# A change to a kernel

A Trainium2 kernel in Tile. Each change is traced through the code before it is run; then its result is given, and at the end why.

## The reference

~~~python
import jax, jax.numpy as jnp
from jax import lax
import numpy as np
D_MODEL = 1024
BATCH = 1
SEQ = 1024
DEPTH = 1
ATT_HEAD_DIM = 64
ATT_HEADS = (D_MODEL // 2) // ATT_HEAD_DIM
ATT_W = ATT_HEADS * ATT_HEAD_DIM
IDX_HEADS = 4
IDX_DIM = 64
TOPK_MAX = 256
Q_BLOCK = 128
HG_KDIM = 128
HG_VDIM = 128
HG_HEADS = (D_MODEL // 2) // HG_VDIM
HG_W = HG_HEADS * HG_VDIM
HG_CHUNK = 64
MIX_W = ATT_W + HG_W
D_FF = 4 * D_MODEL
ROPE_THETA = 10000.0
ALPHA = (2.0 * DEPTH) ** 0.25
BETA = (8.0 * DEPTH) ** -0.25
LN_EPS = 1e-5
RMS_EPS = 1e-6
SPLIT_SIZES = (ATT_W, ATT_W, ATT_W,
               IDX_HEADS * IDX_DIM, IDX_DIM, IDX_HEADS,
               HG_HEADS * HG_KDIM, HG_HEADS * HG_KDIM,
               HG_W, HG_W)
N_IN_COLS = sum(SPLIT_SIZES)
kernel_name = "hymba_dsa_hgrn2_deepnorm"
def _split_points():
    pts, acc = [], 0
    for s in SPLIT_SIZES[:-1]:
        acc += s
        pts.append(acc)
    return pts
def layer_norm(x, g, b):
    xf = x.astype(jnp.float32)
    mu = jnp.mean(xf, axis=-1, keepdims=True)
    var = jnp.mean(jnp.square(xf - mu), axis=-1, keepdims=True)
    y = (xf - mu) * lax.rsqrt(var + LN_EPS) * g.astype(jnp.float32) + b.astype(jnp.float32)
    return y.astype(x.dtype)
def rope(x, pos):
    half = x.shape[-1] // 2
    inv = jnp.power(ROPE_THETA, -jnp.arange(half, dtype=jnp.float32) / half)
    ang = pos[:, None] * inv[None, :]
    cos = jnp.cos(ang)[None, :, None, :]
    sin = jnp.sin(ang)[None, :, None, :]
    xf = x.astype(jnp.float32)
    x1, x2 = xf[..., :half], xf[..., half:]
    return jnp.concatenate([x1 * cos - x2 * sin, x2 * cos + x1 * sin], axis=-1).astype(x.dtype)
def dsa_attention(q, k, v, iq, ik, iw):
    B, S, H, D = q.shape
    topk = min(TOPK_MAX, S // 4)
    n_blocks = S // Q_BLOCK
    kpos = jnp.arange(S, dtype=jnp.int32)
    bidx = jnp.arange(B, dtype=jnp.int32)[:, None, None]
    scale = D ** -0.5
    def block(i):
        start = i * Q_BLOCK
        qb = lax.dynamic_slice_in_dim(q, start, Q_BLOCK, axis=1)
        iqb = lax.dynamic_slice_in_dim(iq, start, Q_BLOCK, axis=1)
        iwb = lax.dynamic_slice_in_dim(iw, start, Q_BLOCK, axis=1)
        qpos = start + jnp.arange(Q_BLOCK, dtype=jnp.int32)
        logits = jnp.einsum('bqhd,bsd->bqhs', iqb, ik).astype(jnp.float32)
        score = jnp.einsum('bqh,bqhs->bqs', iwb.astype(jnp.float32), jax.nn.relu(logits))
        causal = kpos[None, :] <= qpos[:, None]
        score = jnp.where(causal[None], score, -jnp.inf)
        _, idx = lax.top_k(score, topk)
        valid = idx <= qpos[None, :, None]
        ks = k[bidx, idx]
        vs = v[bidx, idx]
        s = jnp.einsum('bqhd,bqkhd->bhqk', qb, ks).astype(jnp.float32) * scale
        s = jnp.where(valid[:, None], s, -jnp.inf)
        p = jax.nn.softmax(s, axis=-1).astype(v.dtype)
        return jnp.einsum('bhqk,bqkhd->bqhd', p, vs)
    out = lax.map(block, jnp.arange(n_blocks, dtype=jnp.int32))
    return out.transpose(1, 0, 2, 3, 4).reshape(B, S, H * D)
def hgrn2(q, f_logit, inp, gate, lb, norm_g):
    B, S, Hh, K = q.shape
    V = inp.shape[-1]
    C = HG_CHUNK
    N = S // C
    f = lb[None, None] + (1.0 - lb[None, None]) * jax.nn.sigmoid(f_logit.astype(jnp.float32))
    logf = jnp.log(f)
    kk = 1.0 - f
    def chunks(a):
        return a.reshape(B, N, C, Hh, a.shape[-1]).transpose(1, 0, 3, 2, 4)
    qc, kc, vc, lc = chunks(q.astype(jnp.float32)), chunks(kk), chunks(inp.astype(jnp.float32)), chunks(logf)
    tri = jnp.arange(C)[:, None] >= jnp.arange(C)[None, :]
    def step(state, xs):
        qh, kh, vh, lh = xs
        b = jnp.cumsum(lh, axis=-2)
        o_inter = jnp.einsum('bhck,bhkv->bhcv', qh * jnp.exp(b), state)
        diff = b[:, :, :, None, :] - b[:, :, None, :, :]
        decay = jnp.exp(jnp.where(tri[None, None, :, :, None], diff, -jnp.inf))
        a = jnp.einsum('bhtk,bhtsk,bhsk->bhts', qh, decay, kh)
        o = o_inter + jnp.einsum('bhts,bhsv->bhtv', a, vh)
        b_last = b[:, :, -1:, :]
        new_state = jnp.exp(b_last[:, :, 0, :])[..., None] * state + \
            jnp.einsum('bhsk,bhsv->bhkv', kh * jnp.exp(b_last - b), vh)
        return new_state, o
    s0 = jnp.zeros((B, Hh, K, V), jnp.float32)
    _, o = lax.scan(step, s0, (qc, kc, vc, lc))
    o = o.transpose(1, 0, 3, 2, 4).reshape(B, S, Hh, V)
    o = o * lax.rsqrt(jnp.mean(jnp.square(o), axis=-1, keepdims=True) + RMS_EPS) * norm_g.astype(jnp.float32)
    o = o * jax.nn.silu(gate.astype(jnp.float32))
    return o.reshape(B, S, Hh * V).astype(inp.dtype)
def setup_inputs(seed: int = 0) -> dict:
    key = jax.random.key(seed)
    ks = jax.random.split(key, 12)
    f32 = jnp.float32
    x = jax.random.normal(ks[0], (BATCH, SEQ, D_MODEL), f32)
    w_in = jax.random.normal(ks[1], (DEPTH, D_MODEL, N_IN_COLS), f32) * D_MODEL ** -0.5
    w_o = jax.random.normal(ks[2], (DEPTH, MIX_W, D_MODEL), f32) * (MIX_W ** -0.5 * BETA)
    lb_logits = jax.random.normal(ks[3], (DEPTH + 1, HG_HEADS, HG_KDIM), f32) * 0.5
    hg_norm_g = 1.0 + 0.02 * jax.random.normal(ks[4], (DEPTH, HG_HEADS, HG_VDIM), f32)
    ln1_g = 1.0 + 0.02 * jax.random.normal(ks[5], (DEPTH, D_MODEL), f32)
    ln1_b = 0.02 * jax.random.normal(ks[6], (DEPTH, D_MODEL), f32)
    w_up = jax.random.normal(ks[7], (DEPTH, D_MODEL, D_FF), f32) * D_MODEL ** -0.5
    w_down = jax.random.normal(ks[8], (DEPTH, D_FF, D_MODEL), f32) * (D_FF ** -0.5 * BETA)
    ln2_g = 1.0 + 0.02 * jax.random.normal(ks[9], (DEPTH, D_MODEL), f32)
    ln2_b = 0.02 * jax.random.normal(ks[10], (DEPTH, D_MODEL), f32)
    return {"x": x, "w_in": w_in, "w_o": w_o, "lb_logits": lb_logits, "hg_norm_g": hg_norm_g,
            "ln1_g": ln1_g, "ln1_b": ln1_b, "w_up": w_up, "w_down": w_down,
            "ln2_g": ln2_g, "ln2_b": ln2_b}
def reference(x, w_in, w_o, lb_logits, hg_norm_g, ln1_g, ln1_b, w_up, w_down, ln2_g, ln2_b):
    B, S, _ = x.shape
    pos = jnp.arange(S, dtype=jnp.float32)
    lower_bounds = jnp.cumsum(jax.nn.softmax(lb_logits.astype(jnp.float32), axis=0), axis=0)
    idx_w_scale = (IDX_HEADS ** -0.5) * (IDX_DIM ** -0.5)
    for l in range(DEPTH):
        proj = x @ w_in[l]
        q, k, v, iq, ik, iw, hq, hf, hi, hg = jnp.split(proj, _split_points(), axis=-1)
        q = rope(q.reshape(B, S, ATT_HEADS, ATT_HEAD_DIM), pos)
        k = rope(k.reshape(B, S, ATT_HEADS, ATT_HEAD_DIM), pos)
        v = v.reshape(B, S, ATT_HEADS, ATT_HEAD_DIM)
        iq = rope(iq.reshape(B, S, IDX_HEADS, IDX_DIM), pos)
        ik = rope(ik.reshape(B, S, 1, IDX_DIM), pos)[:, :, 0, :]
        att = dsa_attention(q, k, v, iq, ik, iw * idx_w_scale)
        hgo = hgrn2(hq.reshape(B, S, HG_HEADS, HG_KDIM),
                    hf.reshape(B, S, HG_HEADS, HG_KDIM),
                    hi.reshape(B, S, HG_HEADS, HG_VDIM),
                    hg.reshape(B, S, HG_HEADS, HG_VDIM),
                    lower_bounds[l], hg_norm_g[l])
        mix = jnp.concatenate([att, hgo], axis=-1) @ w_o[l]
        x = layer_norm(ALPHA * x + mix, ln1_g[l], ln1_b[l])
        h = jnp.square(jax.nn.relu(x @ w_up[l])) @ w_down[l]
        x = layer_norm(ALPHA * x + h, ln2_g[l], ln2_b[l])
    return x
_drawn_inputs = setup_inputs
def setup_inputs(seed=0):
    import zlib
    import numpy as np
    out = dict(_drawn_inputs(seed))
    spreads = {}
    factors = {}
    for name, (base, spread) in spreads.items():
        noise = np.random.default_rng([zlib.crc32(name.encode()), seed]).standard_normal(out[name].shape)
        drawn = base * np.exp(spread * noise) if base else spread * noise
        out[name] = __import__('jax').numpy.asarray(drawn.astype(out[name].dtype))
    for name, factor in factors.items():
        out[name] = (out[name] * factor).astype(out[name].dtype)
    return out
~~~

## The kernel

This version passes the check below.

~~~python
from contextlib import ExitStack
import concourse.bass as bass
import concourse.tile as tile
from concourse import mybir
from concourse._compat import with_exitstack
F32 = mybir.dt.float32
F32R = mybir.dt.float32r
I32 = mybir.dt.int32
U8 = mybir.dt.uint8
F16 = mybir.dt.float16
AF = mybir.ActivationFunctionType
OP = mybir.AluOpType
AX = mybir.AxisListType
PSUM = bass.MemoryType.PSUM
DRAM = bass.MemoryType.DRAM
S = 1024
DM = 1024
P = 128
NT = S // P
NK = DM // P
H = 8
HD = 64
IH = 4
GH = 4
DFF = 4096
TOPK = 256
ALPHA = 2.0 ** 0.25
LN_EPS = 1e-5
RMS_EPS = 1e-6
NEG = -1.0e30
OUTCAST = -3.0e38
CQ, CK, CV, CI, CHQ, CHF, CHI, CHG = 0, 512, 1024, 1536, 1860, 2372, 2884, 3396
NI = 324
@with_exitstack
def layer(ctx, tc, x, w_in, w_o, lb_logits, hg_norm_g, ln1_g, ln1_b, w_up, w_down, ln2_g, ln2_b,
          rope_tab, ident_c, causal_c, level_c, out, probe=None):
    nc = tc.nc
    PE, ACT, DVE, POOL = nc.tensor, nc.scalar, nc.vector, nc.gpsimd
    def dma(dst, src):
        return nc.sync.dma_start(dst, src)
    def rows(ap, c0, c1, k0, nk):
        return ap[k0 * P:(k0 + nk) * P, c0:c1].rearrange("(a p) n -> p a n", p=P)
    def spread(ap, n):
        return bass.AP(tensor=ap.tensor, offset=ap.offset, ap=[[0, P], [1, n]])
    w_in, w_o, w_up, w_down, x = w_in[0], w_o[0], w_up[0], w_down[0], x[0]
    out = out[0]
    base = ctx.enter_context(tc.tile_pool(name="base", bufs=1))
    psum = ctx.enter_context(tc.tile_pool(name="psum", bufs=1, space=PSUM))
    dram = ctx.enter_context(tc.tile_pool(name="dram", bufs=1, space=DRAM))
    def bank(tag, bufs, shape=(P, 512), name="ps"):
        return psum.tile(list(shape), F32, name=name, tag=tag, bufs=bufs)
    def mm_bank(shape=(P, 512)):
        return bank("mm", 4, shape)
    def tr_bank(shape=(P, 4, P)):
        return bank("tr", 2, shape)
    def ou_bank(shape=(P, 512)):
        return bank("ou", 2, shape)
    ident = base.tile([P, P], F32, name="ident")
    dma(ident, ident_c)
    def xt_tile():
        return base.tile([P, 4, NK, P], F32R, name="xt", tag="xt", bufs=4)
    def split_out(hi, lo, src, eng=None):
        ACT.activation(hi, src, AF.Copy)
        (eng or DVE).tensor_tensor(lo, src, hi.bitcast(F32), op=OP.subtract)
    lo_count = [0]
    def weight(srcs, shape, pool_every=2):
        raw = base.tile([P] + shape, F32, name="wraw", tag="wraw", bufs=3)
        off = 0
        for s in srcs:
            n = s.shape[-1]
            if len(shape) == 2:
                dma(raw[:, :, off:off + n], s)
            else:
                dma(raw[:, off:off + n], s)
            off += n
        w = base.tile([P, 2] + shape, F32R, name="w", tag="w", bufs=5)
        lo_count[0] += 1
        split_out(w[:, 0], w[:, 1], raw, POOL if pool_every and lo_count[0] % pool_every == 0 else DVE)
        return w
    def mm3(ps, ah, al, bh, bl, first, last):
        PE.matmul(ps, ah, bh, start=first, stop=False)
        PE.matmul(ps, ah, bl, start=False, stop=False)
        PE.matmul(ps, al, bh, start=False, stop=last)
    es_s = ctx.enter_context(ExitStack())
    s_pool = es_s.enter_context(tc.tile_pool(name="s_pool", bufs=1))
    cs = s_pool.tile([P, NT, 3, 32], F32, name="cs")
    dma(cs, rope_tab)
    causal = s_pool.tile([P, 2 * P], F32, name="causal")
    dma(causal, causal_c)
    level = s_pool.tile([P, 7, P], U8, name="level")
    normg = s_pool.tile([P, 512], F32, name="normg")
    dma(normg, spread(hg_norm_g, 512))
    es_a0 = ctx.enter_context(ExitStack())
    XH = [xt_tile(), xt_tile()]
    XL = [xt_tile(), xt_tile()]
    score = [s_pool.tile([P, P * (3 + j)], F32, name=f"score{j}") for j in range(6)]
    a0 = es_a0.enter_context(tc.tile_pool(name="a0", bufs=1, reuse_waits="tile"))
    levelf = a0.tile([P, 7, P], F32, name="levelf")
    dma(levelf, level_c)
    DVE.tensor_copy(level, levelf)
    for t in range(NT):
        xn = a0.tile([P, DM], F32, name="xn", bufs=3)
        dma(xn, x[t * P:(t + 1) * P, :])
        for g in range(2):
            ps = tr_bank()
            for i in range(4):
                PE.transpose(ps[:, i], xn[:, (4 * g + i) * P:(4 * g + i + 1) * P], ident)
            split_out(XH[t // 4][:, t % 4, 4 * g:4 * g + 4, :], XL[t // 4][:, t % 4, 4 * g:4 * g + 4, :], ps)
    def natural(segs, evac):
        n = sum(b - a for a, b in segs)
        ws = [weight([rows(w_in, a, b, 2 * kp, 2) for a, b in segs], [2, n]) for kp in range(4)]
        for pr in range(4):
            ps = [mm_bank((P, n)) for _ in range(2)]
            for k in range(NK):
                w = ws[k // 2]
                for i in range(2):
                    t = 2 * pr + i
                    mm3(ps[i], XH[t // 4][:, t % 4, k, :], XL[t // 4][:, t % 4, k, :],
                        w[:, 0, k % 2, :], w[:, 1, k % 2, :], k == 0, k == NK - 1)
            for i in range(2):
                evac(2 * pr + i, ps[i])
            yield
    def transposed(segs, evac):
        ws = [weight([rows(w_in, a, b, 2 * kp, 2) for a, b in segs], [2, 512]) for kp in range(4)]
        for c in range(4):
            ps = [mm_bank() for _ in range(2)]
            for k in range(NK):
                w = ws[k // 2]
                sl = slice(c * P, (c + 1) * P)
                for i in range(2):
                    mm3(ps[i].rearrange("p (t n) -> p t n", t=4), w[:, 0, k % 2, sl], w[:, 1, k % 2, sl],
                        XH[i][:, :, k, :], XL[i][:, :, k, :], k == 0, k == NK - 1)
            for i in range(2):
                evac(c, i, ps[i])
            yield
    def rope(pool, ps, t, nh):
        pv = ps.rearrange("p (h b d) -> p h b d", h=nh, b=2)
        t1 = pool.tile([P, nh, 2, 32], F32, name="rope1", tag="rope1", bufs=2)
        t2 = pool.tile([P, nh, 2, 32], F32, name="rope2", tag="rope2", bufs=1)
        DVE.tensor_tensor(t1, pv, cs[:, t, 0:1, :].unsqueeze(1).to_broadcast([P, nh, 2, 32]), op=OP.mult)
        for b in range(2):
            DVE.tensor_tensor(t2[:, :, b, :], pv[:, :, 1 - b, :],
                              cs[:, t, 1 + b:2 + b, :].to_broadcast([P, nh, 32]), op=OP.mult)
        POOL.tensor_tensor(t1, t1, t2, op=OP.add)
        return t1.rearrange("p h b d -> p h (b d)")
    iqs = [a0.tile([P, 768], F32R, name=f"iqs{h}") for h in range(IH)]
    ikh = a0.tile([P, S], F32R, name="ikh")
    ikl = a0.tile([P, S], F32R, name="ikl")
    iw = a0.tile([P, NT, IH], F32, name="iw")
    def idx_evac(t, ps):
        r = rope(a0, ps[:, :320], t, 5)
        rr = a0.tile([P, 5, 2, HD], F32, name="ir", bufs=2)
        for i in range(2):
            POOL.tensor_copy(rr[:, :, i], r)
        rr = rr.rearrange("p h i d -> p h (i d)")
        ACT.activation(iw[:, t, :], ps[:, 320:324], AF.Copy, scale=0.0625)
        sl = slice(t * P, (t + 1) * P)
        tp = tr_bank((P, P))
        PE.transpose(tp, rr[:, 4], ident)
        split_out(ikh[:, sl], ikl[:, sl], tp)
        if t >= 2:
            sq = slice((t - 2) * P, (t - 1) * P)
            tp = tr_bank()
            for h in range(IH):
                PE.transpose(tp[:, h], rr[:, h], ident)
            for h in range(IH):
                ACT.activation(iqs[h][:, sq], tp[:, h], AF.Copy)
                DVE.tensor_tensor(iqs[h][64:, sq], tp[64:, h], iqs[h][64:, sq].bitcast(F32), op=OP.subtract)
    for _ in natural([(CI, CI + NI)], idx_evac):
        pass
    for j in range(6):
        t = j + 2
        W = P * (t + 1)
        for h in range(IH):
            for c0 in range(0, W, 512):
                n = min(512, W - c0)
                ps = mm_bank()
                PE.matmul(ps[:, :n], iqs[h][:, j * P:(j + 1) * P], ikh[:, c0:c0 + n], start=True, stop=False)
                PE.matmul(ps[:, :n], iqs[h][:, j * P:(j + 1) * P], ikl[:, c0:c0 + n], start=False, stop=True)
                sl = slice(c0, c0 + n)
                r = a0.tile([P, 512], F32, name="relu", bufs=3)
                ACT.activation(r[:, :n], ps[:, :n], AF.Relu)
                if h == 0:
                    DVE.tensor_scalar(score[j][:, sl], r[:, :n], iw[:, t, h:h + 1], None, op0=OP.mult)
                else:
                    DVE.scalar_tensor_tensor(score[j][:, sl], r[:, :n], iw[:, t, h:h + 1], score[j][:, sl],
                                             op0=OP.mult, op1=OP.add)
        POOL.affine_select(score[j][:, t * P:], score[j][:, t * P:], pattern=[[-1, P]], compare_op=OP.is_ge,
                           fill=OUTCAST, base=0, channel_multiplier=1)
    if probe and "score" in probe:
        for j in range(6):
            dma(probe["score"][j * P:(j + 1) * P, :P * (3 + j)], score[j])
    es_a0.close()
    es_h = ctx.enter_context(ExitStack())
    h_pool = es_h.enter_context(tc.tile_pool(name="h_pool", bufs=1, reuse_waits="tile"))
    HI = h_pool.tile([P, NT, 512], F32, name="HI")
    es_a1 = ctx.enter_context(ExitStack())
    a1 = es_a1.enter_context(tc.tile_pool(name="a1", bufs=1, reuse_waits="tile"))
    def topk():
        junk = s_pool.tile([P, S], F16, name="junk")
        pos = s_pool.tile([P, S], F16, name="pos")
        cnt = s_pool.tile([P, 6], F32, name="cnt")
        cur = s_pool.tile([P, 6], I32, name="cur")
        cand = s_pool.tile([P, 6], I32, name="cand")
        acc = s_pool.tile([P, 6], I32, name="acc")
        def count(thr, op):
            for j in range(6):
                W = P * (3 + j)
                DVE.tensor_scalar(junk[:, :W], score[j], 0.0 if thr is None else thr[:, j:j + 1], 0.0, op0=op,
                                  op1=OP.add, accum_out=cnt[:, j:j + 1])
        count(None, OP.is_ge)
        DVE.tensor_scalar(cur, cnt, float(TOPK), -1.0, op0=OP.is_lt, op1=OP.mult)
        yield
        for b in range(30, -1, -1):
            DVE.tensor_scalar(cand, cur, 1 << b, None, op0=OP.bitwise_xor)
            count(cand.bitcast(F32), OP.is_ge)
            DVE.tensor_scalar(acc, cnt, float(TOPK), None, op0=OP.is_ge)
            DVE.copy_predicated(cur, acc, cand)
            yield
        thr = cur.bitcast(F32)
        count(thr, OP.is_gt)
        DVE.tensor_scalar(cnt, cnt, -1.0, float(TOPK), op0=OP.mult, op1=OP.add)
        yield
        for j in range(6):
            W = P * (3 + j)
            eq = junk
            DVE.tensor_scalar(eq[:, :W], score[j], thr[:, j:j + 1], None, op0=OP.is_equal)
            DVE.tensor_tensor_scan(pos[:, :W], eq[:, :W], eq[:, :W], 0.0, op0=OP.add, op1=OP.max)
            yield
            DVE.scalar_tensor_tensor(eq[:, :W], pos[:, :W], cnt[:, j:j + 1], eq[:, :W], op0=OP.is_le, op1=OP.mult)
            DVE.scalar_tensor_tensor(score[j], score[j], thr[:, j:j + 1], eq[:, :W], op0=OP.is_gt, op1=OP.add)
            DVE.tensor_scalar(score[j], score[j], -1.0, -NEG, op0=OP.add, op1=OP.mult)
            yield
    lbs = h_pool.tile([P, 2, GH], F32, name="lbs")
    oml = h_pool.tile([P, GH], F32, name="oml")
    def lower_bound():
        raw = a1.tile([8, P], F32, name="lbraw")
        dma(raw, lb_logits.rearrange("r h k -> (r h) k"))
        ps = tr_bank((P, 8))
        PE.transpose(ps, raw, ident[:8, :8])
        e = a1.tile([P, 2, GH], F32, name="lbe")
        m = a1.tile([P, GH], F32, name="lbm")
        ACT.activation(e.rearrange("p r h -> p (r h)"), ps, AF.Copy)
        DVE.tensor_tensor(m, e[:, 0], e[:, 1], op=OP.max)
        DVE.tensor_tensor(e, e, m.unsqueeze(1).to_broadcast([P, 2, GH]), op=OP.subtract)
        ACT.activation(e, e, AF.Exp)
        DVE.tensor_tensor(m, e[:, 0], e[:, 1], op=OP.add)
        DVE.reciprocal(m, m)
        DVE.tensor_tensor(lbs[:, 0], e[:, 0], m, op=OP.mult)
        DVE.tensor_scalar(oml, lbs[:, 0], -1.0, 1.0, op0=OP.mult, op1=OP.add)
    lower_bound()
    def hi_evac(t, ps):
        ACT.activation(HI[:, t, :], ps, AF.Copy)
    hgp = {}
    def hgrn_evac(pair):
        def evac(c, half, ps):
            h = 2 * pair + c % 2
            if c < 2:
                q = a1.tile([P, 4, P], F32, name="hgq", bufs=5)
                ACT.activation(q.rearrange("p c n -> p (c n)"), ps, AF.Copy)
                hgp[h, half, "q"] = q
            else:
                f = a1.tile([P, 512], F32, name="hgf", bufs=3)
                ACT.activation(f, ps, AF.Sigmoid)
                POOL.tensor_scalar(f, f, oml[:, h:h + 1], lbs[:, 0, h:h + 1], op0=OP.mult, op1=OP.add)
                hgp[h, half, "f"] = f
        return evac
    state = {}
    def rms_scale(ss, n, eps):
        POOL.tensor_scalar(ss, ss, 1.0 / n, eps, op0=OP.mult, op1=OP.add)
        POOL.tensor_tensor(ss, ss, mhalf[:, :1].to_broadcast(list(ss.shape)), op=OP.pow)
    mhalf = base.tile([P, 1], F32, name="mhalf")
    POOL.memset(mhalf, -0.5)
    def hgrn_unit(h, half):
        q, f = hgp.pop((h, half, "q")), hgp.pop((h, half, "f"))
        kk = a1.tile([P, 4, P], F32, name="hgk", bufs=2)
        kf = kk.rearrange("p c n -> p (c n)")
        qf = q.rearrange("p c n -> p (c n)")
        tot = a1.tile([P, 512], F32, name="hgt", bufs=2)
        A = a1.tile([P, 4, P], F32, name="hgA", bufs=2)
        POOL.tensor_scalar(kf, f, -1.0, 1.0, op0=OP.mult, op1=OP.add)
        hs = slice(h * P, (h + 1) * P)
        lv = ou_bank((P, 4, P))
        for c in range(4):
            PE.matmul(lv[:, c], kk[:, c], q[:, c], start=True, stop=True)
        DVE.tensor_tensor(A, lv, ident.unsqueeze(1).to_broadcast([P, 4, P]), op=OP.mult)
        POOL.tensor_tensor(qf, qf, f, op=OP.mult)
        yield
        T, off = f, 0
        for li in range(7):
            m = 1 << li
            lv = ou_bank((P, 4, P))
            for c in range(4):
                PE.matmul(lv[:, c], kk[:, c], q[:, c], start=True, stop=True)
            DVE.copy_predicated(A, level[:, li:li + 1, :].to_broadcast([P, 4, P]), lv)
            nb = 256 // m
            T2 = T.rearrange("p (b two) -> p b two", two=2)
            qv = qf.rearrange("p (b two m) -> p b two m", two=2, m=m)
            kv = kf.rearrange("p (b two m) -> p b two m", two=2, m=m)
            POOL.tensor_tensor(qv[:, :, 1, :], qv[:, :, 1, :], T2[:, :, 0:1].to_broadcast([P, nb, m]), op=OP.mult)
            POOL.tensor_tensor(kv[:, :, 0, :], kv[:, :, 0, :], T2[:, :, 1:2].to_broadcast([P, nb, m]), op=OP.mult)
            Tn = tot[:, off:off + nb]
            POOL.tensor_tensor(Tn, T2[:, :, 0], T2[:, :, 1], op=OP.mult)
            T, off = Tn, off + nb
            yield
        tp = tr_bank()
        for c in range(4):
            PE.transpose(tp[:, c], kk[:, c], ident)
        kt = a1.tile([P, 4, P], F32, name="hgkt", bufs=2)
        ACT.activation(kt, tp, AF.Copy)
        U = ou_bank((P, 4, P))
        nu = 4 if half == 0 else 3
        for c in range(nu):
            PE.matmul(U[:, c], kt[:, c], HI[:, 4 * half + c, hs], start=True, stop=True)
        st = []
        for c in range(4):
            st.append(state.get(h))
            if c < nu:
                s = a1.tile([P, P], F32, name="hgst", bufs=9)
                if state.get(h) is None:
                    DVE.tensor_copy(s, U[:, c])
                else:
                    DVE.scalar_tensor_tensor(s, state[h], T[:, c:c + 1], U[:, c], op0=OP.mult, op1=OP.add)
                state[h] = s
        yield
        o = ou_bank((P, 4, P))
        for c in range(4):
            PE.matmul(o[:, c], A[:, c], HI[:, 4 * half + c, hs], start=True, stop=st[c] is None)
            if st[c] is not None:
                PE.matmul(o[:, c], q[:, c], st[c], start=False, stop=True)
        ss = a1.tile([P, 4], F32, name="hgss", bufs=2)
        for c in range(4):
            sq = a1.tile([P, P], F32, name="hgsq", bufs=2)
            ACT.activation(sq, o[:, c], AF.Square, accum_out=ss[:, c:c + 1])
        rms_scale(ss, P, RMS_EPS)
        for c in range(4):
            DVE.scalar_tensor_tensor(HI[:, 4 * half + c, hs], o[:, c], ss[:, c:c + 1], normg[:, hs],
                                     op0=OP.mult, op1=OP.mult)
        yield
    def hgrn(pair):
        for half in range(2):
            for u in range(2):
                yield from hgrn_unit(2 * pair + u, half)
    qd = dram.tile([S, 1024], F32, name="qd")
    kd = dram.tile([S, 1024], F32, name="kd")
    vd = dram.tile([S, 512], F32, name="vd")
    def qk_evac(dst):
        def evac(t, ps):
            r = rope(a1, ps, t, H)
            for i in range(2):
                dma(dst[t * P:(t + 1) * P].rearrange("p (h i d) -> p h i d", h=H, i=2)[:, :, i], r)
        return evac
    def v_evac(t, ps):
        r = a1.tile([P, 512], F32, name="vr", tag="rope1", bufs=2)
        ACT.activation(r, ps, AF.Copy)
        dma(vd[t * P:(t + 1) * P, :], r)
    def gate_evac(t, ps):
        g = a1.tile([P, 512], F32, name="gate", tag="rope1", bufs=2)
        ACT.activation(g, ps, AF.Sigmoid)
        DVE.tensor_tensor(g, g, ps, op=OP.mult)
        POOL.tensor_tensor(HI[:, t, :], HI[:, t, :], g, op=OP.mult)
    def step(gens, n=1):
        for g in gens:
            for _ in range(n):
                if next(g, StopIteration) is StopIteration:
                    break
    tk = topk()
    main = [natural([(CHI, CHI + 512)], hi_evac),
            transposed([(CHQ, CHQ + 256), (CHF, CHF + 256)], hgrn_evac(0)),
            transposed([(CHQ + 256, CHQ + 512), (CHF + 256, CHF + 512)], hgrn_evac(1)),
            natural([(CK, CK + 512)], qk_evac(kd)),
            natural([(CQ, CQ + 512)], qk_evac(qd)),
            natural([(CV, CV + 512)], v_evac)]
    side = [[], [], [hgrn(0)], [], [], []]
    g0 = g1 = iter(())
    for i, g in enumerate(main):
        if i == 2:
            g0 = hgrn(0)
        if i == 3:
            for _ in g0:
                pass
            g1 = hgrn(1)
        for _ in g:
            step([tk], 2)
            step([g0], 9)
            step([g1], 5)
    for _ in g1:
        pass
    for _ in tk:
        pass
    for _ in natural([(CHG, CHG + 512)], gate_evac):
        pass
    if probe and "hgo" in probe:
        for t in range(NT):
            dma(probe["hgo"][t * P:(t + 1) * P, :], HI[:, t, :])
    if probe and "bias" in probe:
        for j in range(6):
            dma(probe["bias"][j * P:(j + 1) * P, :P * (3 + j)], score[j])
    if probe and "v" in probe:
        for t in range(NT):
            pass
    es_a1.close()
    MH = [xt_tile(), xt_tile()]
    ML = [xt_tile(), xt_tile()]
    for t in range(NT):
        ps = tr_bank()
        for i in range(4):
            PE.transpose(ps[:, i], HI[:, t, i * P:(i + 1) * P], ident)
        split_out(MH[t // 4][:, t % 4, 4:, :], ML[t // 4][:, t % 4, 4:, :], ps)
    es_h.close()
    es_b = ctx.enter_context(ExitStack())
    bp = es_b.enter_context(tc.tile_pool(name="bp", bufs=1, reuse_waits="tile"))
    scale = HD ** -0.5
    VA = bp.tile([P, NT, 512], F32, name="VA")
    dma(VA, vd.rearrange("(t p) n -> p t n", p=P))
    for hp in range(4):
        att = bp.tile([P, NT, P], F32, name="att")
        for hh in range(2):
            h = 2 * hp + hh
            kn = bp.tile([P, NT, P], F32, name="kn")
            qn = bp.tile([P, NT, P], F32, name="qn")
            dma(kn, kd[:, h * P:(h + 1) * P].rearrange("(t p) n -> p t n", p=P))
            dma(qn, qd[:, h * P:(h + 1) * P].rearrange("(t p) n -> p t n", p=P))
            ks = base.tile([P, 2, S], F32R, name="ks", tag="w", bufs=5)
            qs = bp.tile([P, S], F32R, name="qs", bufs=2)
            for g in range(2):
                gs = slice(g * 512, (g + 1) * 512)
                tp = tr_bank()
                for i in range(4):
                    PE.transpose(tp[:, i], kn[:, 4 * g + i], ident)
                split_out(ks[:, 0, gs], ks[:, 1, gs], tp.rearrange("p a b -> p (a b)"))
                tp = tr_bank()
                for i in range(4):
                    PE.transpose(tp[:, i], qn[:, 4 * g + i], ident)
                tf = tp.rearrange("p a b -> p (a b)")
                ACT.activation(qs[:, gs], tf, AF.Copy)
                DVE.tensor_tensor(qs[64:, gs], tf[64:], qs[64:, gs].bitcast(F32), op=OP.subtract)
            sums = bp.tile([P, NT], F32, name="sums", bufs=2)
            o = ou_bank((P, NT, HD))
            for t in range(NT):
                W = P * (t + 1)
                mask = causal[:, P:] if t == 0 else causal if t == 1 else score[t - 2]
                pr = bp.tile([P, S], F32, name="pr", bufs=3)
                mx = bp.tile([P, 2], F32, name="mx", bufs=4)
                for ci, c0 in enumerate(range(0, W, 512)):
                    n = min(512, W - c0)
                    ps = mm_bank()
                    PE.matmul(ps[:, :n], qs[:, t * P:(t + 1) * P], ks[:, 0, c0:c0 + n], start=True, stop=False)
                    PE.matmul(ps[:, :n], qs[:, t * P:(t + 1) * P], ks[:, 1, c0:c0 + n], start=False, stop=True)
                    DVE.tensor_tensor_reduce(pr[:, c0:c0 + n], ps[:, :n], mask[:, c0:c0 + n], 1.0,
                                             -3.0e38 if ci == 0 else mx[:, 0:1], op0=OP.add, op1=OP.max,
                                             accum_out=mx[:, ci:ci + 1])
                nm = bp.tile([P, 1], F32, name="nm", bufs=4)
                POOL.tensor_scalar(nm, mx[:, (W - 1) // 512:(W - 1) // 512 + 1], -scale, None, op0=OP.mult)
                ACT.activation(pr[:, :W], pr[:, :W], AF.Exp, bias=nm, scale=scale, accum_out=sums[:, t:t + 1])
                pt = bp.tile([P, NT, P], F32, name="pt", bufs=2)
                for g in range(0, t + 1, 4):
                    n = min(4, t + 1 - g)
                    tp = tr_bank()
                    for i in range(n):
                        PE.transpose(tp[:, i], pr[:, (g + i) * P:(g + i + 1) * P], ident)
                    if (t + g // 4 + h) % 2:
                        ACT.activation(pt[:, g:g + n], tp[:, :n], AF.Copy)
                    else:
                        DVE.tensor_copy(pt[:, g:g + n], tp[:, :n])
                for g in range(t + 1):
                    PE.matmul(o[:, t], pt[:, g], VA[:, g, h * HD:(h + 1) * HD], start=g == 0, stop=g == t)
            DVE.reciprocal(sums, sums)
            DVE.tensor_tensor(att[:, :, hh * HD:(hh + 1) * HD], o, sums.unsqueeze(2).to_broadcast([P, NT, HD]),
                              op=OP.mult)
        if probe and "att" in probe:
            dma(probe["att"][:, hp * P:(hp + 1) * P].rearrange("(t p) n -> p t n", p=P), att)
        for g in range(2):
            tp = tr_bank()
            for i in range(4):
                PE.transpose(tp[:, i], att[:, 4 * g + i], ident)
            split_out(MH[g][:, :, hp, :], ML[g][:, :, hp, :], tp)
    es_b.close()
    es_s.close()
    fp = ctx.enter_context(tc.tile_pool(name="fp", bufs=1, reuse_waits="tile"))
    ACC = fp.tile([P, NT, DM], F32, name="ACC")
    def ln_consts(g, b):
        gt = fp.tile([P, DM], F32, name="lng")
        bt = fp.tile([P, DM], F32, name="lnb")
        dma(gt, spread(g, DM))
        dma(bt, spread(b, DM))
        return gt, bt
    def layer_norm(t, gb):
        st = fp.tile([P, 2, 6], F32, name="bst", bufs=2)
        mv = fp.tile([P, 2], F32, name="bmv", bufs=2)
        for i in range(2):
            DVE.bn_stats(st[:, i], ACC[:, t, i * 512:(i + 1) * 512])
        DVE.bn_aggr(mv, st)
        rms_scale(mv[:, 1:2], 1, LN_EPS)
        DVE.tensor_scalar(ACC[:, t], ACC[:, t], mv[:, 0:1], mv[:, 1:2], op0=OP.subtract, op1=OP.mult)
        DVE.tensor_tensor(ACC[:, t], ACC[:, t], gb[0], op=OP.mult)
        DVE.tensor_tensor(ACC[:, t], ACC[:, t], gb[1], op=OP.add)
    ln1 = ln_consts(ln1_g, ln1_b)
    NH, NL = [None] * 2, [None] * 2
    for half in range(2):
        cs_ = slice(half * 512, half * 512 + 512)
        ws = [weight([rows(w_o, half * 512, half * 512 + 512, 2 * kp, 2)], [2, 512]) for kp in range(4)]
        for prt in range(4):
            ps = [mm_bank() for _ in range(2)]
            for k in range(NK):
                for i in range(2):
                    t = 2 * prt + i
                    mm3(ps[i], MH[t // 4][:, t % 4, k, :], ML[t // 4][:, t % 4, k, :],
                        ws[k // 2][:, 0, k % 2, :], ws[k // 2][:, 1, k % 2, :], k == 0, k == NK - 1)
            for i in range(2):
                t = 2 * prt + i
                xr = fp.tile([P, 512], F32, name="xr", bufs=3)
                dma(xr, x[t * P:(t + 1) * P, cs_])
                DVE.scalar_tensor_tensor(ACC[:, t, cs_], xr, ALPHA, ps[i], op0=OP.mult, op1=OP.add)
                if half == 1:
                    layer_norm(t, ln1)
    for t in range(NT):
        if t % 4 == 0:
            NH[t // 4], NL[t // 4] = xt_tile(), xt_tile()
        for g in range(2):
            ps = tr_bank()
            for i in range(4):
                PE.transpose(ps[:, i], ACC[:, t, (4 * g + i) * P:(4 * g + i + 1) * P], ident)
            split_out(NH[t // 4][:, t % 4, 4 * g:4 * g + 4, :], NL[t // 4][:, t % 4, 4 * g:4 * g + 4, :], ps)
    if probe and "x1" in probe:
        for t in range(NT):
            dma(probe["x1"][t * P:(t + 1) * P, :], ACC[:, t])
    ln2 = ln_consts(ln2_g, ln2_b)
    ND = DFF // P
    CH = 2
    for c in range(ND // CH):
        wu = [weight([w_up[:, (c * CH + d) * P:(c * CH + d + 1) * P].rearrange("(a p) n -> p a n", p=P)], [NK, P])
              for d in range(CH)]
        wd = [weight([w_down[(c * CH + d) * P:(c * CH + d + 1) * P, :]], [DM]) for d in range(CH)]
        hh = {}
        for half in range(2):
            for d in range(CH):
                ps = ou_bank()
                for k in range(NK):
                    mm3(ps.rearrange("p (t n) -> p t n", t=4), wu[d][:, 0, k], wu[d][:, 1, k],
                        NH[half][:, :, k, :], NL[half][:, :, k, :], k == 0, k == NK - 1)
                r = fp.tile([P, 512], F32, name="r", bufs=2)
                ACT.activation(r, ps, AF.Relu)
                h2 = fp.tile([P, 512], F32, name="h2", bufs=2)
                POOL.tensor_tensor(h2, r, r, op=OP.mult)
                ht = fp.tile([P, 2, 512], F32R, name="ht", bufs=6)
                split_out(ht[:, 0], ht[:, 1], h2)
                hh[half, d] = ht
        for t in range(NT):
            for g in range(2):
                gs = slice(g * 512, (g + 1) * 512)
                ts = slice((t % 4) * P, (t % 4 + 1) * P)
                ps = mm_bank()
                for d in range(CH):
                    ht = hh[t // 4, d]
                    mm3(ps, ht[:, 0, ts], ht[:, 1, ts], wd[d][:, 0, gs], wd[d][:, 1, gs], d == 0, d == CH - 1)
                if c == 0:
                    DVE.scalar_tensor_tensor(ACC[:, t, gs], ACC[:, t, gs], ALPHA, ps, op0=OP.mult, op1=OP.add)
                else:
                    DVE.tensor_tensor(ACC[:, t, gs], ACC[:, t, gs], ps, op=OP.add)
            if c == ND // CH - 1:
                layer_norm(t, ln2)
                dma(out[t * P:(t + 1) * P, :], ACC[:, t])
_INS = ["x", "w_in", "w_o", "lb_logits", "hg_norm_g", "ln1_g", "ln1_b", "w_up", "w_down", "ln2_g", "ln2_b"]
def _tables():
    import numpy as np
    half = HD // 2
    inv = np.power(np.float32(10000.0), -np.arange(half, dtype=np.float32) / np.float32(half)).astype(np.float32)
    ang = (np.arange(S, dtype=np.float32)[:, None] * inv[None, :]).astype(np.float32)
    cos, sin = np.cos(ang).astype(np.float32), np.sin(ang).astype(np.float32)
    tab = np.stack([cos, -sin, sin], 1).reshape(NT, P, 3, half).transpose(1, 0, 2, 3)
    causal = np.zeros((P, 2 * P), np.float32)
    causal[:, P:] = np.where(np.arange(P)[None, :] <= np.arange(P)[:, None], 0.0, NEG)
    level = np.zeros((P, 7, P), np.float32)
    s, t = np.arange(P)[:, None], np.arange(P)[None, :]
    for i in range(7):
        m = 1 << i
        level[:, i] = (s // (2 * m) == t // (2 * m)) & ((s // m) % 2 == 0) & ((t // m) % 2 == 1)
    return {"rope_tab": np.ascontiguousarray(tab), "ident_c": np.eye(P, dtype=np.float32),
            "causal_c": causal, "level_c": level}
def kernel(**inputs):
    import numpy as np
    import concourse.bacc as bacc
    from concourse.bass_utils import run_bass_kernel_spmd
    nc = bacc.Bacc("TRN2", target_bir_lowering=False, num_devices=1)
    arrays, args = {}, []
    for name, a in [(n, inputs[n]) for n in _INS] + list(_tables().items()):
        a = np.ascontiguousarray(a)
        arrays[f"in_{name}_dram"] = a
        args.append(nc.dram_tensor(f"in_{name}_dram", a.shape, mybir.dt.from_np(a.dtype), kind="ExternalInput").ap())
    out = nc.dram_tensor("out_0_dram", (1, S, DM), F32, kind="ExternalOutput").ap()
    with tile.TileContext(nc) as tc:
        layer(tc, *args, out)
    r = run_bass_kernel_spmd(nc, [arrays], core_ids=[0])
    return r.results[0]["out_0_dram"]
~~~

## The check

Each version is built for the chip and then run in the instruction-level simulator with its race detector on. The run must end, and the outputs must be finite and agree with the reference within bounds. A version can fail by a data race, a semaphore race, a deadlock, NaN or inf, wrong values, a read of memory that it has not written, or a refusal by the build. The simulator fills memory that was never written with NaN and refuses most reads of bytes that still belong to an earlier tile. Tile gives a tile its slot at its first write; tiles of one tag take their slots in the order in which the code first writes them, while other ready work may be reordered; a deadlock over slots is found when the kernel is built.

## Change 1, to the kernel above

~~~diff
--- before.py
+++ after.py
@@ -7,6 +7,7 @@
 F32R = mybir.dt.float32r
 I32 = mybir.dt.int32
 U8 = mybir.dt.uint8
+I8 = mybir.dt.int8
 F16 = mybir.dt.float16
 AF = mybir.ActivationFunctionType
 OP = mybir.AluOpType
@@ -174,7 +175,7 @@
         for h in range(IH):
             for c0 in range(0, W, 512):
                 n = min(512, W - c0)
-                ps = mm_bank()
+                ps = ou_bank()
                 PE.matmul(ps[:, :n], iqs[h][:, j * P:(j + 1) * P], ikh[:, c0:c0 + n], start=True, stop=False)
                 PE.matmul(ps[:, :n], iqs[h][:, j * P:(j + 1) * P], ikl[:, c0:c0 + n], start=False, stop=True)
                 sl = slice(c0, c0 + n)
@@ -196,41 +197,92 @@
     HI = h_pool.tile([P, NT, 512], F32, name="HI")
     es_a1 = ctx.enter_context(ExitStack())
     a1 = es_a1.enter_context(tc.tile_pool(name="a1", bufs=1, reuse_waits="tile"))
-    def topk():
-        junk = s_pool.tile([P, S], F16, name="junk")
-        pos = s_pool.tile([P, S], F16, name="pos")
-        cnt = s_pool.tile([P, 6], F32, name="cnt")
-        cur = s_pool.tile([P, 6], I32, name="cur")
-        cand = s_pool.tile([P, 6], I32, name="cand")
-        acc = s_pool.tile([P, 6], I32, name="acc")
-        def count(thr, op):
-            for j in range(6):
-                W = P * (3 + j)
-                DVE.tensor_scalar(junk[:, :W], score[j], 0.0 if thr is None else thr[:, j:j + 1], 0.0, op0=op,
-                                  op1=OP.add, accum_out=cnt[:, j:j + 1])
-        count(None, OP.is_ge)
+    NB = 3
+    junk = s_pool.tile([P, S], U8, name="junk")
+    equal = s_pool.tile([P, S], F16, name="equal")
+    pos = s_pool.tile([P, S], F16, name="pos")
+    thr = s_pool.tile([P, 6], F32, name="thr")
+    rest = s_pool.tile([P, 6], F32, name="rest")
+    wide = [P * (3 + j) for j in range(6)]
+    def reach(j, at, op, res):
+        DVE.tensor_scalar(junk[:, :wide[j]], score[j], at, 0.0, op0=op, op1=OP.add, accum_out=res)
+    def topk_counts():
+        cnt = s_pool.tile([P, NB], F32, name="cnt")
+        cand = s_pool.tile([P, NB], I32, name="cand")
+        acc = s_pool.tile([P, NB], I32, name="acc")
+        cur = thr[:, :NB].bitcast(I32)
+        for j in range(NB):
+            reach(j, 0.0, OP.is_ge, cnt[:, j:j + 1])
         DVE.tensor_scalar(cur, cnt, float(TOPK), -1.0, op0=OP.is_lt, op1=OP.mult)
         yield
         for b in range(30, -1, -1):
             DVE.tensor_scalar(cand, cur, 1 << b, None, op0=OP.bitwise_xor)
-            count(cand.bitcast(F32), OP.is_ge)
+            for j in range(NB):
+                reach(j, cand[:, j:j + 1].bitcast(F32), OP.is_ge, cnt[:, j:j + 1])
             DVE.tensor_scalar(acc, cnt, float(TOPK), None, op0=OP.is_ge)
             DVE.copy_predicated(cur, acc, cand)
             yield
-        thr = cur.bitcast(F32)
-        count(thr, OP.is_gt)
-        DVE.tensor_scalar(cnt, cnt, -1.0, float(TOPK), op0=OP.mult, op1=OP.add)
+    def topk_signs():
+        n = 6 - NB
+        sjunk = s_pool.tile([P, S], I8, name="sjunk")
+        cnt = s_pool.tile([P, n], F32, name="scnt")
+        cand = s_pool.tile([P, n], I32, name="scand")
+        cur = s_pool.tile([P, n], I32, name="scur")
+        acc = s_pool.tile([P, n], I32, name="sacc")
+        need = s_pool.tile([P, n], F32, name="need")
+        for j in range(n):
+            DVE.memset(need[:, j:j + 1], float(2 * TOPK - wide[NB + j]))
+        def signs(bias):
+            for j in range(n):
+                ACT.activation(sjunk[:, :wide[NB + j]], score[NB + j], AF.Sign,
+                               bias=0.0 if bias is None else bias[:, j:j + 1], scale=1.0,
+                               accum_out=cnt[:, j:j + 1])
+        signs(None)
+        DVE.tensor_tensor(cnt, cnt, need, op=OP.is_lt)
+        DVE.tensor_scalar(cur, cnt, -1.0, None, op0=OP.mult)
+        DVE.tensor_scalar(cur, cur, -(1 << 31), None, op0=OP.bitwise_xor)
         yield
-        for j in range(6):
-            W = P * (3 + j)
-            eq = junk
-            DVE.tensor_scalar(eq[:, :W], score[j], thr[:, j:j + 1], None, op0=OP.is_equal)
-            DVE.tensor_tensor_scan(pos[:, :W], eq[:, :W], eq[:, :W], 0.0, op0=OP.add, op1=OP.max)
-            yield
-            DVE.scalar_tensor_tensor(eq[:, :W], pos[:, :W], cnt[:, j:j + 1], eq[:, :W], op0=OP.is_le, op1=OP.mult)
-            DVE.scalar_tensor_tensor(score[j], score[j], thr[:, j:j + 1], eq[:, :W], op0=OP.is_gt, op1=OP.add)
+        for b in range(30, -1, -1):
+            DVE.tensor_scalar(cand, cur, 1 << b, None, op0=OP.bitwise_xor)
+            signs(cand.bitcast(F32))
+            DVE.tensor_tensor(acc, cnt, need, op=OP.is_ge)
+            DVE.copy_predicated(cur, acc, cand)
+            yield
+        t = thr[:, NB:]
+        DVE.tensor_scalar(t.bitcast(I32), cur, -(1 << 31), None, op0=OP.bitwise_xor)
+        least = s_pool.tile([P, n], F32, name="least")
+        for j in range(n):
+            w = wide[NB + j]
+            reach(NB + j, t[:, j:j + 1], OP.is_gt, cnt[:, j:j + 1])
+            for c in range(0, w, 512):
+                hide = a1.tile([P, 512], F32, name="hide", tag="rope1", bufs=2)[:, :min(512, w - c)]
+                sc = score[NB + j][:, c:min(w, c + 512)]
+                DVE.tensor_scalar(hide, sc, t[:, j:j + 1], -OUTCAST, op0=OP.is_le, op1=OP.mult)
+                DVE.tensor_tensor_reduce(hide, hide, sc, 1.0, least[:, j:j + 1] if c else -OUTCAST, op0=OP.add,
+                                         op1=OP.min, accum_out=least[:, j:j + 1])
+            yield
+        DVE.tensor_scalar(acc, cnt, float(TOPK), None, op0=OP.is_ge)
+        DVE.copy_predicated(t, acc, least)
+        yield
+    def select(js):
+        for j in js:
+            w = wide[j]
+            reach(j, thr[:, j:j + 1], OP.is_gt, rest[:, j:j + 1])
+            DVE.tensor_scalar(rest[:, j:j + 1], rest[:, j:j + 1], -1.0, float(TOPK), op0=OP.mult, op1=OP.add)
+            DVE.tensor_scalar(equal[:, :w], score[j], thr[:, j:j + 1], None, op0=OP.is_equal)
+            DVE.tensor_tensor_scan(pos[:, :w], equal[:, :w], equal[:, :w], 0.0, op0=OP.add, op1=OP.max)
+            yield
+            DVE.scalar_tensor_tensor(equal[:, :w], pos[:, :w], rest[:, j:j + 1], equal[:, :w], op0=OP.is_le,
+                                     op1=OP.mult)
+            DVE.scalar_tensor_tensor(score[j], score[j], thr[:, j:j + 1], equal[:, :w], op0=OP.is_gt, op1=OP.add)
             DVE.tensor_scalar(score[j], score[j], -1.0, -NEG, op0=OP.add, op1=OP.mult)
             yield
+    def topk_a():
+        yield from topk_counts()
+        yield from select(range(NB))
+    def topk_b():
+        yield from topk_signs()
+        yield from select(range(NB, 6))
     lbs = h_pool.tile([P, 2, GH], F32, name="lbs")
     oml = h_pool.tile([P, GH], F32, name="oml")
     def lower_bound():
@@ -359,37 +411,28 @@
         ACT.activation(g, ps, AF.Sigmoid)
         DVE.tensor_tensor(g, g, ps, op=OP.mult)
         POOL.tensor_tensor(HI[:, t, :], HI[:, t, :], g, op=OP.mult)
-    def step(gens, n=1):
-        for g in gens:
-            for _ in range(n):
-                if next(g, StopIteration) is StopIteration:
-                    break
-    tk = topk()
     main = [natural([(CHI, CHI + 512)], hi_evac),
             transposed([(CHQ, CHQ + 256), (CHF, CHF + 256)], hgrn_evac(0)),
+            natural([(CK, CK + 512)], qk_evac(kd)),
             transposed([(CHQ + 256, CHQ + 512), (CHF + 256, CHF + 512)], hgrn_evac(1)),
-            natural([(CK, CK + 512)], qk_evac(kd)),
             natural([(CQ, CQ + 512)], qk_evac(qd)),
-            natural([(CV, CV + 512)], v_evac)]
-    side = [[], [], [hgrn(0)], [], [], []]
-    g0 = g1 = iter(())
-    for i, g in enumerate(main):
-        if i == 2:
-            g0 = hgrn(0)
-        if i == 3:
-            for _ in g0:
-                pass
-            g1 = hgrn(1)
+            natural([(CV, CV + 512)], v_evac),
+            natural([(CHG, CHG + 512)], gate_evac)]
+    side = [[topk_a(), 0, 26, 38], [topk_b(), 0, 26, 42], [hgrn(0), 8, 16, 40], [hgrn(1), 16, 24, 40]]
+    at = 0
+    for g in main:
         for _ in g:
-            step([tk], 2)
-            step([g0], 9)
-            step([g1], 5)
-    for _ in g1:
-        pass
-    for _ in tk:
-        pass
-    for _ in natural([(CHG, CHG + 512)], gate_evac):
-        pass
+            at += 1
+            for s in side:
+                gen, a, b, n = s
+                if a < at <= b:
+                    for _ in range(n * (at - a) // (b - a) - n * (at - a - 1) // (b - a)):
+                        next(gen, None)
+            if at in (16, 24, 26):
+                for s in side:
+                    if s[2] == at:
+                        for _ in s[0]:
+                            pass
     if probe and "hgo" in probe:
         for t in range(NT):
             dma(probe["hgo"][t * P:(t + 1) * P, :], HI[:, t, :])
~~~

### Trace

1. The diff, in order.
- `I8` is added.
- Index logits move from tag "mm" (4 bufs) to "ou" (2 bufs).
- `topk` is split. `topk_counts` handles j=0..2 (W=384, 512, 640). `topk_signs` handles j=3..5 (W=768, 896, 1024) with ScalarE `Sign`. `select` does the tie logic.
- New s_pool tiles are `equal`, `thr`, `rest`, `sjunk`, `scnt`, `scand`, `scur`, `sacc`, `need`, `least`; `junk` is now U8. `hide` goes in a1 tag "rope1".
- The main order becomes HI, pair 0, K, pair 1, Q, V, gate. Side generators are paced by `at`, 1..28.

2. PSUM tag. A `[P, 512]` F32 tile is one 2 KiB bank, and "ou" has two. mm 4 + tr 2 + ou 2 = 8 banks, unchanged. Each tile has two matmuls and one Relu read before release, and no other "ou" user exists in the a0 phase. Closed by `ACT.activation(r[:, :n], ps[:, :n], AF.Relu)`.

3. `topk_counts`. `cur = thr[:, :NB].bitcast(I32)` is written by the initial `DVE.tensor_scalar(cur, cnt, ...)`, then updated for b=30..0. The formula matches the old one on three columns. `junk` holds 0/1, which U8 can represent, and the count goes to the F32 `cnt`. `topk_b` also writes `junk`, but on VectorE through tracked tiles. Columns of `thr` are 0..2 for one generator and 3..5 for the other.

4. Generator schedule. `topk_a` yields 1+31+6 = 38. `topk_b` yields 1+31+3+1+6 = 42. A unit yields 1+7+1+1 = 10, and four units make 40. The constants agree. Pair 0's projection ends at at=8, and hgrn(0) begins at 9 and is drained at 16. Pair 1's projection is at 13..16, and hgrn(1) runs 17..24. The gate projection is at 25..28, after the drain at 24, so `HI` is normalised before `HI[:, t, :] * g`. `topk` drains at 26, before attention reads `score`.

5. Slots: can "hgq" (5) or "hgf" (3) deadlock with pair 1 overlapping hgrn(0)? At at=13, 20 yields have run, so two q tiles are live and two more arrive. At 14 two more make six, minus any released. The sixth waits for unit 3 of pair 0, whose matmuls use "ou" and "tr" banks, not the "mm" bank held by the waiting evacuation. For f, at 15 one is live and two arrive. At 16 two more come, and the last waits for unit (2, 0), which needs only h2's q and f, both written earlier in their tags. No cycle appears.

6. Sign search, start. `signs(None)` gives pos − neg. It is compared with `need` = 512 − W, i.e. −256, −384, −512. That means pos + zero/2 ≥ 256. If it fails, cur = −1, xor the sign bit = 0x7fffffff. Otherwise 0 becomes 0x80000000. So `cur` holds the negated threshold as bits. b=30 gives cand 0x3fffffff (threshold about −2) or 0xc0000000 (threshold +2). Middle and last trips refine the lower bits, with `acc` meaning the count is high enough. `bias=cand` and scale 1 match score − threshold. ScalarE applies the affine as one fused multiply-add (the Trainium skill, "ScalarE: Activation LUTs"), so the difference keeps its sign.

7. Where does the search end? For distinct scores with K-th largest s, at threshold s the count is 255 + 1/2 < 256, which is refused. The next float below s gives 256 and is accepted. So t lands just under s, and `reach(..., OP.is_gt, ...)` returns 256. The final block must then raise t to the smallest score above t. `acc` is 1 for such rows, so `DVE.copy_predicated(t, acc, least)` always takes `least` there.

8. Is `least` that smallest score? The lines are `DVE.tensor_scalar(hide, sc, t[:, j:j + 1], -OUTCAST, op0=OP.is_le, op1=OP.mult)` and then a reduce with `op0=OP.add, op1=OP.min`, starting from 3.0e38.
- A score above t: hide 0, sum = the score.
- An ordinary score at or below t: 3.0e38 + score, about 3.0e38, out of the way.
- A masked entry: `affine_select` stored `fill=OUTCAST` = −3.0e38. It is ≤ t, so hide = +3.0e38, the exact negation in fp32. The sum is 3.0e38 − 3.0e38 = 0.

9. Follow the 0. For j=3, W=768 and t=5, so columns 640..767 hold the diagonal block. Row p has fills at columns 640+p+1..767, so every row but p=127 has at least one. Chunk c=512 (columns 512..767) covers them, and its init is `least` from chunk 0. So `least` = min(s, 0). j=4 and j=5 repeat this with the diagonal at 768 and 896, also in the second chunk. Whenever s > 0, `least` = 0 and `thr` becomes 0.

10. Is s > 0 in practice? The scores sum four relu terms times signed random weights, and 256 of at most 1024 are wanted. Unless a row's weights are nearly all negative, about half of the scores are positive, so the 256th largest is positive in most rows. Rows with s ≤ 0 are unharmed.

11. Effect in `select`. `reach(j, thr, OP.is_gt, rest)` counts every positive score, often several hundred. `rest` = 256 − count goes negative, so `pos <= rest` is false everywhere. The `is_gt` term marks all positives as kept. The bias written to `score` is 0 for more than 256 keys. Query blocks t=5, 6, 7 then run softmax over too many keys, and nothing later restores the limit. The result is finite: each row keeps some keys.

12. Remaining places. `hide` shares "rope1" with the same 2 KiB shape per partition, and all its accesses are tracked. `least`, `need` and `scnt` are written before their first reads; `least` at c=0 takes the immediate −OUTCAST. The int8 output takes −1, 0, 1, and `-(1 << 31)` fits a 32-bit pattern. The Trainium skill does not say how the builder treats an int8 `activation` output with an accumulator. New s_pool bytes are a few KiB per partition.

13. Weighing. Banks, schedule, slots and the sign search hold. The certain fault is the masked entry that cancels to 0 in `hide + sc`, lowering the threshold to 0 in most rows of the last three blocks. A build refusal over int8 or the immediate remains a small possibility. The forecast is finite attention output over too many keys, beyond the bounds.

Verdict before the run: it gives wrong values (chance of passing: 5 in 100).

### Result

The version gave wrong values.

~~~text
output 0 (1, 1024, 1024): relative error 1.095e-01 (under 2e-2 is asked for); farthest at (0, 702, 323): -0.49619075655937195 for 1.117821455001831
~~~

## Trying a fix

Steps 8 and 9 found this fault. Row 702 of the message lies in block t=5, hence `score[3]`, the first that `topk_signs` handles. The repair must keep `hide + sc` of a masked entry large; the hiding constant is the source and covers every chunk.

~~~diff
--- before.py
+++ after.py
@@ -258,5 +258,5 @@
                 hide = a1.tile([P, 512], F32, name="hide", tag="rope1", bufs=2)[:, :min(512, w - c)]
                 sc = score[NB + j][:, c:min(w, c + 512)]
-                DVE.tensor_scalar(hide, sc, t[:, j:j + 1], -OUTCAST, op0=OP.is_le, op1=OP.mult)
+                DVE.tensor_scalar(hide, sc, t[:, j:j + 1], 3.4e38, op0=OP.is_le, op1=OP.mult)
                 DVE.tensor_tensor_reduce(hide, hide, sc, 1.0, least[:, j:j + 1] if c else -OUTCAST, op0=OP.add,
                                          op1=OP.min, accum_out=least[:, j:j + 1])
~~~

A masked entry now sums to 3.4e38 - 3.0e38, about 4e37, far above any score; an ordinary hidden score stays near 3.4e38, still finite in fp32. Scores above t still add 0 and stay exact, so `least` becomes the 256th largest where `acc` is 1. No tile or dependency changes. The remaining risk is a second fault in the sign counts, or the same `least` column serving as start and result, hidden until now. Chance of passing: 88 in 100.

The patched version gave wrong values.

~~~text
output 0 (1, 1024, 1024): relative error 1.008e-01 (under 2e-2 is asked for); farthest at (0, 702, 323): -0.49619075655937195 for 1.117821216583252
~~~

### A second try, on top of the first

Row 702 keeps its error, so the 0 cancellation is gone or nearly so, and a fault it accompanied shows. `topk_a` and `topk_b` share `equal` and `pos`, and `select` yields between filling and using them. By the `side` counts, at 23 `topk_a` makes call 33, filling them for j=0; `topk_b` then makes call 37, refilling them for j=3. At 24 call 34 uses j=3's values for j=0, call 35 fills j=1, and call 38 uses that for j=3, rows 640 to 767, which hold 702. A key both above `thr` and marked by the foreign `equal` gives 2, hence a bias of +1.0e30 that takes the softmax. The change's two generators set this off. The repair must make fill and use one uninterrupted piece; dropping that yield needs no second tile pair.

~~~diff
--- before.py
+++ after.py
@@ -272,5 +272,4 @@
             DVE.tensor_scalar(equal[:, :w], score[j], thr[:, j:j + 1], None, op0=OP.is_equal)
             DVE.tensor_tensor_scan(pos[:, :w], equal[:, :w], equal[:, :w], 0.0, op0=OP.add, op1=OP.max)
-            yield
             DVE.scalar_tensor_tensor(equal[:, :w], pos[:, :w], rest[:, j:j + 1], equal[:, :w], op0=OP.is_le,
                                      op1=OP.mult)
~~~

Each j now fills and uses `equal` and `pos` before the other generator can run, so j=0 and j=3 read their own ties. `junk` is never read and the columns of `thr` and `rest` are disjoint. The generators yield 35 and 39 times against counts of 38 and 42; surplus calls of `next(gen, None)` do nothing. No tile is added. A further fault in the sign search remains possible but unlikely, since the arithmetic recounts correctly. Chance of passing: 91 in 100.

The patched version passed the check.

The pass confirms that dropping the `yield` cures the split; nothing ran on a chip. Given up is the finer pacing: 35 and 39 yields stand against 38 and 42. The pass came with the 3.4e38 line in place, so it does not itself show whether the check needs that line. "so the 0 cancellation is gone or nearly so" does not follow from row 702. Call 38 takes j=1's data in columns 0..511 alone, and j=1 was exposed too: call 38 rewrites `equal` before call 36 reads it.

## Why change 1 failed

A value in scratch shared by two generators must not live across a `yield` at which the other can overwrite it; the rule follows from the code. Before the change one `topk` ran alone, so its own `yield` between scan and use was harmless. Tile faithfully orders the accesses as written, so a chip would compute the same wrong selection (not run). The `hide` rule: a hiding constant must not cancel the fill that it is added to.

The trace in hindsight. Right outcome, but the wrong main cause. Steps 8 to 11 decided it, and mending those `hide`/`least` lines moved the error only from 1.095e-01 to 1.008e-01. So step 13's "The certain fault" does not alone account for the failure, and "beyond the bounds" was not shown of it. By the printed arithmetic `least` is 0 in a row with a masked entry and a positive 256th score. That the first patch changed the output shows that `thr` took a wrong `least` somewhere. How often it did remains open, since `acc` also rests on how `Sign` treats zero. Step 10's "about half of the scores are positive" was an estimate.

Step 13's "Banks, schedule, slots and the sign search hold" is false for the schedule: a's call 33 is followed by b's 36 and 37 before a's 34. Step 4 counted the 38 and 42 yields correctly but never laid the calls side by side; step 3 checked the shared `junk`, not `equal` and `pos`.

To carry over. When one generator is split into two that are interleaved, list every scratch tile they share and lay their calls out by number: no shared value may be written before a yield and read after it if the other can overwrite it in between.
